# A change to a kernel

A Trainium2 kernel in Tile. Each change is traced through the code before it is run; then its result is given, and at the end why.

## The inputs

From the reference program:

~~~python
D_MODEL = 1024
BATCH = 1
SEQ = 512
DEPTH = 2
GRID_W = 64
CTX_LEN = 256
HEAD_DIM = 64
A_HEADS = 6
A_KV_HEADS = 2
WINDOW = 128
WIN_BLK = 128
B_HEADS = 4
B_QK_DIM = 32
C_HEADS = 6
NA_KH = 8
NA_KW = 16
Q_BLK = 128
N_MOD = 6
D_FF_RAW = -(-8 * D_MODEL // 3)
D_FF = -(-D_FF_RAW // 256) * 256
MIX_WIDTH = (A_HEADS + B_HEADS + C_HEADS) * HEAD_DIM
A_Q_W = A_HEADS * HEAD_DIM
A_KV_W = A_KV_HEADS * HEAD_DIM
B_QK_W = B_HEADS * 2 * B_QK_DIM
B_V_W = B_HEADS * HEAD_DIM
C_W = C_HEADS * HEAD_DIM
PROJ_WIDTH = A_Q_W + 2 * A_KV_W + 2 * B_QK_W + B_V_W + 3 * C_W
ROPE_BASE = 10000.0
LN_EPS = 1e-5
NEG_INF = -1e30
kernel_name = "hybrid_dit_parallel_head_groups"
_drawn_inputs = setup_inputs
def setup_inputs(seed: int = 0) -> dict:
    key = jax.random.key(seed)
    ks = jax.random.split(key, 24)
    f32 = jnp.float32
    beta = (8.0 * DEPTH) ** -0.25
    def nrm(k, shape, scale):
        return jax.random.normal(k, shape, f32) * scale
    return {
        "x": nrm(ks[0], (BATCH, SEQ, D_MODEL), 1.0),
        "c": nrm(ks[1], (BATCH, D_MODEL), 1.0),
        "ctx": nrm(ks[2], (BATCH, CTX_LEN, D_MODEL), 1.0),
        "c_ctx": nrm(ks[3], (D_MODEL,), 1.0),
        "w_ada": nrm(ks[4], (DEPTH, D_MODEL, N_MOD * D_MODEL), 0.5 * D_MODEL ** -0.5),
        "b_ada": nrm(ks[5], (DEPTH, N_MOD * D_MODEL), 0.02),
        "w_in": nrm(ks[6], (DEPTH, D_MODEL, PROJ_WIDTH), D_MODEL ** -0.5),
        "w_o": nrm(ks[7], (DEPTH, MIX_WIDTH, D_MODEL), beta * MIX_WIDTH ** -0.5),
        "sink": nrm(ks[8], (DEPTH, A_HEADS), 0.5),
        "lam_q1": nrm(ks[9], (DEPTH, B_QK_DIM), 0.1),
        "lam_k1": nrm(ks[10], (DEPTH, B_QK_DIM), 0.1),
        "lam_q2": nrm(ks[11], (DEPTH, B_QK_DIM), 0.1),
        "lam_k2": nrm(ks[12], (DEPTH, B_QK_DIM), 0.1),
        "subln_g": 1.0 + nrm(ks[13], (DEPTH, HEAD_DIM), 0.02),
        "na_bias": nrm(ks[14], (DEPTH, C_HEADS, 2 * NA_KH - 1, 2 * NA_KW - 1), 0.1),
        "ln1_g": 1.0 + nrm(ks[15], (DEPTH, D_MODEL), 0.02),
        "ln1_b": nrm(ks[16], (DEPTH, D_MODEL), 0.02),
        "w_ffn_in": nrm(ks[17], (DEPTH, D_MODEL, 2 * D_FF), D_MODEL ** -0.5),
        "w_ffn_out": nrm(ks[18], (DEPTH, D_FF, D_MODEL), beta * D_FF ** -0.5),
        "ln2_g": 1.0 + nrm(ks[19], (DEPTH, D_MODEL), 0.02),
        "ln2_b": nrm(ks[20], (DEPTH, D_MODEL), 0.02),
    }
def setup_inputs(seed=0):
    import zlib
    import numpy as np
    out = dict(_drawn_inputs(seed))
    spreads = {}
    factors = {'ctx': 3.431,
     'b_ada': 5.31,
     'sink': 64.0,
     'lam_q1': 8.0,
     'lam_k1': 8.0,
     'lam_q2': 8.0,
     'lam_k2': 8.0,
     'subln_g': 52.56,
     'na_bias': 64.0}
    for name, (base, spread) in spreads.items():
        noise = np.random.default_rng([zlib.crc32(name.encode()), seed]).standard_normal(out[name].shape)
        drawn = base * np.exp(spread * noise) if base else spread * noise
        out[name] = jnp.asarray(drawn.astype(out[name].dtype))
    for name, factor in factors.items():
        out[name] = (out[name] * factor).astype(out[name].dtype)
    return out
~~~

## The kernel

This version passes the check below. Parts that the changes do not touch are left out, as marked.

~~~python
import math
from contextlib import ExitStack
import numpy as np
import concourse.bass as bass
import concourse.tile as tile
from concourse import mybir
from concourse._compat import with_exitstack
F32 = mybir.dt.float32
F32R = mybir.dt.float32r
BF16 = mybir.dt.bfloat16
AF = mybir.ActivationFunctionType
ALU = mybir.AluOpType
AX = mybir.AxisListType
P = 128
D = 1024
KD = 8
SEQ = 512
CTX = 256
NT = SEQ + CTX
DEPTH = 2
DFF = 2816
KF = 22
NEG = -1e30
EPS = 1e-5
ALPHA = (2.0 * DEPTH) ** 0.25
QS = {"a": 0.125, "b": 32.0 ** -0.5, "c": 0.125}
PROJ = [("ak", 0), ("aq", 0), ("av", 0), ("aq", 1), ("aq", 2)]
# ... lines 28 to 31 left out
PROJ_COL = {"aq": 0, "ak": 384, "av": 512, "bq": 640, "bk": 896, "bv": 1152, "cq": 1408, "ck": 1792, "cv": 2176}
NPROJ = len(PROJ)
H0 = 0
G0 = 12288
VR, VSL = G0, 1536
QR, QSL = VR + 3 * VSL, 1536
KR, KSL = QR + 2 * QSL, 1536
# ... lines 39 to 41 left out
RTOT = W0 + 2 * WSL
SM = {}
# ... lines 44 to 47 left out
NSM = _c
def ffn_out_blocks(l):
    if l == 0:
        return [(f, k) for half in range(2) for f in range(KD) for k in range(11 * half, 11 * half + 11)]
    return [(f, k) for f in range(KD) for k in range(KF)]
@with_exitstack
def hybrid_dit_kernel(ctx: ExitStack, tc, xc, small, cbc, w_ada, w_in, w_o, w_fi, w_fo, cbias, rope, consts, out):
    nc = tc.nc
    cp = ctx.enter_context(tc.tile_pool(name="cp", bufs=1))
    pp = ctx.enter_context(tc.tile_pool(name="pp", bufs=3))
    tp = ctx.enter_context(tc.tile_pool(name="tp", bufs=4))
    rp = ctx.enter_context(tc.tile_pool(name="rp", bufs=3))
    st = ctx.enter_context(tc.tile_pool(name="st", bufs=16))
    dp = ctx.enter_context(tc.tile_pool(name="dp", bufs=1, space=bass.MemoryType.DRAM))
    ps = ctx.enter_context(tc.tile_pool(name="ps", bufs=1, space=bass.MemoryType.PSUM))
    R = cp.tile([P, RTOT], F32R, name="R")
    OZ = cp.tile([P, KD, NT], F32, name="OZ")
    RB = cp.tile([P, 2048], F32, name="RB")
    MK = cp.tile([P, 640], F32, name="MK")
    ident = cp.tile([P, P], F32, name="ident")
    bones = cp.tile([P, P], F32, name="bones")
    ones32 = cp.tile([P, 32], F32, name="ones32")
    mean_w = cp.tile([P, P], F32, name="mean_w")
    sm = cp.tile([P, NSM - 256], F32, name="sm")
    cs32 = cp.tile([P, KD, 32], F32, name="cs32")
    mod = [cp.tile([P, 2, 48], F32, name=f"mod{l}") for l in range(DEPTH)]
    ab = cp.tile([P, DEPTH, 2, 2, 2, KD], F32, name="ab")
    gp = cp.tile([P, DEPTH, 2, 2, KD], F32, name="gp")
    lam = cp.tile([P, DEPTH], F32, name="lam")
    nsink = cp.tile([P, 12], F32, name="nsink")
    gs = cp.tile([P, DEPTH], F32, name="gs")
    epsb = cp.tile([P, 1], F32, name="epsb")
    def G():
        return ps.tile([P, 512], F32, tag="g", name="g", bufs=2)
    def X():
        return ps.tile([P, 512], F32, tag="x", name="x", bufs=2)
    def SB():
        return ps.tile([P, 1024], F32, tag="s", name="s", bufs=2)
    x2d = dp.tile([KD, P, SEQ], F32, name="x2d")
    def T():
        return tp.tile([P, 512], F32, tag="t", name="t")
    def PT_(n=NT):
        return pp.tile([P, NT], F32, tag="P", name="P")[:, 0:n]
    def S1(n=1):
        return st.tile([P, 4], F32, tag="s", name="s")[:, 0:n]
    def smc(name, off=0, n=None):
        c, w = SM[name]
        return sm[:, c + off:c + off + (w - off if n is None else n)]
    def rows(base, stride):
        def f(k, part, c0, n):
            o = base + (2 * k + part) * stride + c0
            return R[:, o:o + n]
        return f
# ... lines 101 to 104 left out
    ADA_PROJ = {}
# ... lines 106 to 111 left out
    for n in range(NPROJ):
        chunks.append(("in", 0, n))
        chunks += [("ada", 0, c) for c in ADA_PROJ[n]]
    chunks += [("o", 0, f) for f in range(KD)]
    ada1 = 0
    for hf in range(2):
        for i in range(22 * hf, 22 * hf + 22):
            chunks.append(("fi", 0, i))
            if i >= 6 and ada1 < 48:
                chunks.append(("ada", 1, ada1))
                ada1 += 1
        for i in range(11 * hf, 11 * hf + 11):
            chunks.append(("fo", 0, i))
            if ada1 < 48 and hf == 0:
                chunks.append(("ada", 1, ada1))
                ada1 += 1
    assert ada1 == 48
    chunks += [("fo2", 0, i) for i in range(11, 22)]
    chunks += [("in", 1, i) for i in range(NPROJ)]
    chunks += [("o", 1, f) for f in range(KD)]
    chunks += [("fi", 1, i) for i in range(44)]
    chunks += [("fo", 1, i) for i in range(22)]
    src = {"ada": w_ada, "in": w_in, "o": w_o, "fi": w_fi, "fo": w_fo, "fo2": w_fo}
    pos = {c: i for i, c in enumerate(chunks)}
    wnext = {}
    _w = [c for c in chunks if c[0] != "ada"]
    for i, c in enumerate(_w[:-1]):
        wnext[c] = _w[i + 1]
    DEST = {("o", 0, 2): G0, ("o", 0, 3): EV0, ("o", 0, 4): QR, ("o", 0, 5): QR + 2048, ("o", 0, 6): QR + 4096,
            ("o", 0, 7): G0 + 2048,
            ("o", 1, 2): 8192, ("o", 1, 3): 10240, ("o", 1, 4): G0, ("o", 1, 5): QR, ("o", 1, 6): QR + 2048,
            ("o", 1, 7): QR + 4096,
            ("in", 1, 0): PT0, ("in", 1, 2): PT0 + 2048}
    for l in range(2):
        DEST.update({("fi", l, 2): PT0, ("fi", l, 3): PT0 + 2048, ("fi", l, 4): PT0 + 4096, ("fi", l, 5): EV0})
    for i in range(4):
        DEST[("fo", 1, 16 + i)] = 2048 * i
    RAW = 3
    raw = {}
    split = {}
    state = {"dma": 0, "slot": 0, "last": -1, "w": None}
    owner = {}
    def load_to(i):
        while state["dma"] < min(i, len(chunks)):
            j = state["dma"]
            kind, l, n = chunks[j]
            t = rp.tile([P, 1024], F32, tag="raw", name="raw")
            nc.sync.dma_start(out=t, in_=src[kind][l, n])
            raw[j] = t
            state["dma"] += 1
    def split_one(key):
        j = pos[key]
        kind, l, n = key
        load_to(j + 1)
        t = raw.pop(j)
        if key in DEST:
            o = DEST[key]
        else:
            o = W0 + (state["slot"] % 2) * WSL
            state["slot"] += 1
            owner[o] = key
        hi, lo = R[:, o:o + 1024], R[:, o + 1024:o + 2048]
        sc = 0.125 if kind == "in" and PROJ[n][0] in ("aq", "cq") else 1.0
        nc.scalar.activation(out=hi, in_=t, func=AF.Copy, scale=sc)
        nc.vector.scalar_tensor_tensor(out=lo, in0=t, scalar=sc, in1=hi.bitcast(F32), op0=ALU.mult, op1=ALU.subtract)
        split[key] = (o, hi, lo)
    def chunk(key, pre=True):
        j = pos[key]
        if j > state["last"]:
            state["last"] = j
        if key not in split:
            split_one(key)
        o, hi, lo = split[key]
        assert key in DEST or owner[o] == key, key
        if state["w"] != key:
            state["w"] = key
            if pre and key in wnext:
                presplit(wnext[key])
            load_to(state["last"] + 1 + RAW)
        return hi, lo
    def presplit(key):
        if key not in split and pos[key] < state["dma"] + 1 and pos[key] - state["last"] <= RAW:
            split_one(key)
    def raw_chunk(key):
        j = pos[key]
        assert j > state["last"], (key, chunks[state["last"]])
        state["last"] = j
        load_to(j + 1)
        t = raw.pop(j)
        load_to(j + RAW)
        return t
    def mm(outp, lhsT, rhs, start, stop):
        nc.tensor.matmul(out=outp, lhsT=lhsT, rhs=rhs, start=start, stop=stop)
    def gemm_step(wh, wl, kk, src_, k, c0, nn, outp, first, last):
        a, b = wh[:, kk * P:(kk + 1) * P], wl[:, kk * P:(kk + 1) * P]
        mh, ml = src_(k, 0, c0, nn), src_(k, 1, c0, nn)
        mm(outp, a, mh, first, False)
        mm(outp, a, ml, False, False)
        mm(outp, b, mh, False, last)
        return 3 * 0.2165 * nn / 512
    deferred = []
    def flush_deferred():
        while deferred:
            deferred.pop(0)()
    def weave(main, side, lead=0.0):
        tm, ts = 0.0, -lead
        side = iter(side)
        alive = True
        for q in main:
            tm += q
            while alive and ts <= tm:
                try:
                    ts += next(side)
                except StopIteration:
                    alive = False
        for _ in side:
            pass
    def drain(g):
        for _ in g:
            pass
    def ada_pe(c):
        t = raw_chunk(("ada", 0, c))
        b = G()
        for k in range(KD):
            g = k % 4
            nc.tensor.matmul(out=b[32 * g:32 * g + 32, 0:P], lhsT=cs32[:, k, :], rhs=t[:, k * P:(k + 1) * P],
                             start=(k < 4), stop=(k >= 4), tile_position=(0, 32 * g))
        a = T()[:, 0:P]
        nc.scalar.copy(out=a, in_=b[:, 0:P])
        def fin():
            nc.tensor.transpose(out=b[:, 0:P], in_=a, identity=ident)
            r = S1(2)
            nc.vector.tensor_reduce(out=r, in_=b[:, 0:P].rearrange("p (g m) -> p m g", g=4)[:, 0:2, :], axis=AX.X, op=ALU.add)
            nc.vector.tensor_scalar(out=mod[0][:, :, c], in0=r, scalar1=smc("b_ada", c, 1),
                                    scalar2=1.0 if c // 8 in (1, 4) else 0.0, op0=ALU.add, op1=ALU.add)
        return fin
    def ada_dve(c):
        t = raw_chunk(("ada", 1, c))
        for s in range(2 if c < 16 else 1):
            nc.vector.tensor_tensor_reduce(out=T().bitcast(BF16), in0=t, in1=RB[:, 1024 * s:1024 * s + 1024], scale=1.0,
                                           scalar=smc("b_ada", 48 + c, 1), op0=ALU.mult, op1=ALU.add,
                                           accum_out=mod[1][:, s, c:c + 1])
        if c in (15, 39):
            v = mod[1][:, :, c - 7:c + 1] if c == 15 else mod[1][:, 0, c - 7:c + 1]
            nc.vector.tensor_scalar(out=v, in0=v, scalar1=1.0, scalar2=None, op0=ALU.add)
    def modc(l, s, which, f):
        c = 8 * which + f
        return mod[l][:, s, c:c + 1]
    def lnp(l, which):
        return smc("ln", l * 32 + which * 8, 8)
    def make_ab(l, ln, s, ml, scx, shx):
        g, b = lnp(l, 2 * ln), lnp(l, 2 * ln + 1)
        sc = mod[ml][:, s, 8 * scx:8 * scx + 8]
        sh = mod[ml][:, s, 8 * shx:8 * shx + 8]
        nc.vector.tensor_tensor(out=ab[:, l, ln, s, 0, :], in0=g, in1=sc, op=ALU.mult)
        t = st.tile([P, 8], F32, tag="s8", name="s8", bufs=2)
        nc.vector.tensor_tensor(out=t, in0=b, in1=sc, op=ALU.mult)
        nc.vector.tensor_tensor(out=ab[:, l, ln, s, 1, :], in0=t, in1=sh, op=ALU.add)
    def make_gate(l, w):
        ns = 2 if l == 0 else 1
        c = 16 if w == 0 else 40
        nc.vector.tensor_scalar(out=gp[:, l, w, 0:ns, :], in0=mod[l][:, 0:ns, c:c + 8], scalar1=1.0 / ALPHA, scalar2=None, op0=ALU.mult)
    class Sums:
        t = None
        def get(self):
            if self.t is None:
                self.t = SB()
            return self.t
    def resid(l, w, f, s, c0, n, acc, sb):
        z = OZ[:, f, c0:c0 + n]
        nc.vector.scalar_tensor_tensor(out=z, in0=acc, scalar=gp[:, l, w, s, f:f + 1], in1=z, op0=ALU.mult, op1=ALU.add)
        q = T()[:, 0:n]
        nc.scalar.activation(out=q, in_=z, func=AF.Square)
        def sums():
            j = f % 4
            for o, v in ((0, z), (512, q)):
                nc.tensor.matmul(out=sb.get()[32 * j:32 * j + 32, o:o + n], lhsT=ones32, rhs=v,
                                 start=(f < 4), stop=(f >= 4), tile_position=(0, 32 * j))
        deferred.append(sums)
    def ln(l, w, s, c0, n, sb, last=False):
        hd = h_sq if (l == 1 and w == 0) else h_nt
        su, sq = sb.get()[:, 0:n], sb.get()[:, 512:512 + n]
        t1, t2 = T()[:, 0:n], T()[:, 0:n]
        nc.scalar.copy(out=t1, in_=su)
        nc.scalar.copy(out=t2, in_=sq)
        yield 1.2 * n / 512
        mm(su, mean_w, t1, True, True)
        mm(sq, mean_w, t2, True, True)
        m2 = T()[:, 0:n]
        nc.scalar.activation(out=m2, in_=su, func=AF.Square)
        nc.vector.tensor_tensor(out=m2, in0=sq, in1=m2, op=ALU.subtract)
        nc.vector.tensor_scalar(out=m2, in0=m2, scalar1=0.0, scalar2=EPS / ALPHA ** 2, op0=ALU.max, op1=ALU.add)
        nc.scalar.activation(out=m2, in_=m2, func=AF.Sqrt)
        rs, mr = PT_(n), PT_(n)
        nc.vector.reciprocal(out=rs, in_=m2)
        nc.vector.tensor_tensor(out=mr, in0=su, in1=rs, op=ALU.mult)
        yield 3.5 * n / 512
        for f in range(KD):
            z = OZ[:, f, c0:c0 + n]
            nc.vector.tensor_tensor(out=z, in0=z, in1=rs, op=ALU.mult)
            nc.vector.tensor_tensor(out=z, in0=z, in1=mr, op=ALU.subtract)
            if last:
                o = T()[:, 0:n]
                nc.scalar.activation(out=o, in_=z, func=AF.Identity, scale=lnp(l, 2)[:, f:f + 1], bias=lnp(l, 3)[:, f:f + 1])
                nc.sync.dma_start(out=out[f, :, c0:c0 + n], in_=o)
                yield 1.4 * n / 512
                continue
            A, B = ab[:, l, w, s, 0, f:f + 1], ab[:, l, w, s, 1, f:f + 1]
            hi, lo = hd(f, 0, c0, n), hd(f, 1, c0, n)
            t = T()[:, 0:n]
            nc.vector.tensor_scalar(out=t, in0=z, scalar1=A, scalar2=B, op0=ALU.mult, op1=ALU.add)
            nc.scalar.copy(out=hi, in_=t)
            nc.vector.tensor_tensor(out=lo, in0=t, in1=hi.bitcast(F32), op=ALU.subtract)
            if w == 0 or s == 0:
                nc.gpsimd.tensor_scalar(out=z, in0=z, scalar1=lnp(l, 2 * w)[:, f:f + 1], scalar2=lnp(l, 2 * w + 1)[:, f:f + 1],
                                        op0=ALU.mult, op1=ALU.add)
                if w == 1:
                    nc.sync.dma_start(out=x2d[f], in_=z)
            yield 2.3 * n / 512
    scr = {}
    done = set()
    def perm_q(a):
        return a.rearrange("p (r j c) -> p j r c", r=8, j=4)
    def out_q(a):
        return a.rearrange("p (j r c) -> p j r c", j=4, r=8)
    def c_order(o, i):
        i4 = i.rearrange("p (r c) -> p r c", c=64)[:, :, 8:56].rearrange("p r (t c) -> p t r c", c=16)
        ie = i.rearrange("p (r e c) -> p r e c", r=8, c=8)[:, :, 0:8:7, :]
        return ((o[:, 0:384].rearrange("p (t r c) -> p t r c", r=8, c=16), i4),
                (o[:, 384:512].rearrange("p (r e c) -> p r e c", r=8, c=8), ie))
    ev_i = [0]
    def ev_slot():
        o = EV0 + (ev_i[0] % 2) * EVSL
        ev_i[0] += 1
        return o
    vslot = {}
    v_i = [0]
    vuse = {}
    def proj(l, n, only=None, pre=True):
        kind, i = PROJ[n]
        grp, typ = kind
        key = (l, kind, i)
        wh, wl = chunk(("in", l, n), pre)
        streams = [(0, 0, SEQ)]
        if l == 0 or typ != "q":
            streams.append((1, SEQ, CTX))
        if only is not None:
            streams = [q for q in streams if q[0] in only]
        if typ == "v":
            if key not in vslot:
                vs = VR + (v_i[0] % 3) * VSL
                v_i[0] += 1
                while vuse.get(vs, 0) > 0:
                    yield None
                vuse[vs] = (6 if grp == "a" else 2) * (2 if l == 0 else 1)
                vslot[key] = vs
            vs = vslot[key]
        elif key not in scr:
            scr[key] = dp.tile([P, 2, NT], F32R, name=f"scr_{l}_{kind}_{i}")
        final = streams[-1][0] == 1 or (l == 1 and typ == "q")
        for s, c0, nn in streams:
            acc = G()[:, 0:nn]
            for k in range(KD):
                yield gemm_step(wh, wl, k, h_nt, k, c0, nn, acc, k == 0, k == KD - 1)
                if k == 3:
                    flush_deferred()
            if typ == "v":
                t = T()
                if s == 0 and grp == "c":
                    for dv, sv in c_order(t, acc):
                        nc.scalar.copy(out=dv, in_=sv)
                else:
                    nc.scalar.copy(out=t[:, 0:nn], in_=acc)
                def vfin(t=t, s=s, nn=nn, vs=vs, key=key):
                    b2 = G()
                    nk = nn // P
                    for q in range(nk):
                        nc.tensor.transpose(out=b2[:, q * P:(q + 1) * P], in_=t[:, q * P:(q + 1) * P], identity=ident)
                    k0 = 0 if s == 0 else 4
                    V = R[:, vs:vs + VSL].rearrange("p (k h t d) -> p k h t d", k=6, h=2, t=2)
                    iv = b2[:, 0:nn].rearrange("p (k h d) -> p k h d", h=2, d=64)
                    nc.scalar.copy(out=V[:, k0:k0 + nk, :, 0, :], in_=iv)
                    nc.vector.tensor_tensor(out=V[:, k0:k0 + nk, :, 1, :], in0=iv,
                                            in1=V[:, k0:k0 + nk, :, 0, :].bitcast(F32), op=ALU.subtract)
                    if s == 1:
                        done.add(key)
                deferred.append(vfin)
                continue
            eo = ev_slot()
            hi, lo = R[:, eo:eo + nn], R[:, eo + nn:eo + 2 * nn]
            sc = QS["b"] if kind == "bq" else 1.0
            if s == 0 and grp in "ab":
                o = 0 if grp == "a" else 1024
                cos, sin = RB[:, o:o + 512], RB[:, o + 512:o + 1024]
                sw = T()
                q = T()
                m = [(a + 16) % 32 if grp == "a" else a ^ 8 for a in range(32)]
                nc.vector.stream_shuffle(out=sw, in_=acc, mask=m)
                nc.vector.tensor_tensor(out=q, in0=acc, in1=cos, op=ALU.mult)
                nc.gpsimd.tensor_tensor(out=sw, in0=sw, in1=sin, op=ALU.mult)
                nc.vector.tensor_tensor(out=q, in0=q, in1=sw, op=ALU.add)
                nc.scalar.activation(out=hi, in_=q, func=AF.Copy, scale=sc)
                nc.vector.scalar_tensor_tensor(out=lo, in0=q, scalar=sc, in1=hi.bitcast(F32), op0=ALU.mult, op1=ALU.subtract)
            elif s == 0 and typ == "q":
                nc.scalar.copy(out=out_q(hi), in_=perm_q(acc))
                nc.vector.tensor_tensor(out=out_q(lo), in0=perm_q(acc), in1=out_q(hi).bitcast(F32), op=ALU.subtract)
            elif s == 0:
                for (hv, sv), (lv, _) in zip(c_order(hi, acc), c_order(lo, acc)):
                    nc.scalar.copy(out=hv, in_=sv)
                    nc.vector.tensor_tensor(out=lv, in0=sv, in1=hv.bitcast(F32), op=ALU.subtract)
            else:
                nc.scalar.activation(out=hi, in_=acc, func=AF.Copy, scale=sc)
                nc.vector.scalar_tensor_tensor(out=lo, in0=acc, scalar=sc, in1=hi.bitcast(F32), op0=ALU.mult, op1=ALU.subtract)
            nc.sync.dma_start(out=scr[key][:, :, c0:c0 + nn].bitcast(F32),
                              in_=R[:, eo:eo + 2 * nn].rearrange("p (t n) -> p t n", t=2).bitcast(F32))
        if typ != "v" and final:
            done.add(key)
        if n == 10:
            nc.vector.memset(RB[:, 1792:2048], 0.0)
    q_i, k_i = [0], [0]
    qs, ks = {}, {}
    cb_i = [0]
    cbs = {}
    def heads(l):
        out_ = []
        for h in range(6):
            out_.append(("a", h))
        for h in range(4):
            out_.append(("b", h))
        for h in range(6):
            out_.append(("c", h))
        return out_
    def needs(l, grp, h):
        if grp == "a":
            return [(l, "ak", 0), (l, "aq", h // 2)]
        return [(l, grp + "k", h // 2), (l, grp + "q", h // 2)]
    def load_head(l, grp, h):
        nq = NT if l == 0 else SEQ
        qsl = QR + (q_i[0] % 2) * QSL
        q_i[0] += 1
# ... lines 452 to 454 left out
        if grp == "b":
# ... lines 456 to 459 left out
            Q = R[:, qsl:qsl + 2 * NT].rearrange("p (m n) -> p m n", m=2)
            K = R[:, ksl:ksl + 2 * NT].rearrange("p (m n) -> p m n", m=2)
# ... lines 462 to 471 left out
        if grp == "c" or h % 3 == 0:
            ksl = KR + (k_i[0] % 2) * KSL
            k_i[0] += 1
            K = R[:, ksl:ksl + 2 * NT].rearrange("p (m n) -> p m n", m=2)
# ... lines 476 to 484 left out
    def load_bias(l, h):
        o = (cb_i[0] % 2) * 768
        cb_i[0] += 1
        cbs[(l, h)] = o
        nc.sync.dma_start(out=RB[:, o:o + 768], in_=cbias[l, h])
    class Unit:
        pass
    def attn(l):
# ... lines 493 to 505 left out
        def load_upto(i, force):
            while loaded[0] <= min(i, len(hl) - 1):
                g, h = hl[loaded[0]]
                ok = all(x in done for x in needs(l, g, h))
                if not ok:
                    return False
                load_head(l, g, h)
                loaded[0] += 1
            return True
        def scores(u):
            PF = u.S = SB()
# ... lines 517 to 533 left out
            K = [R[:, ksl + e * NT:ksl + (e + 1) * NT] for e in range(2)]
# ... lines 535 to 540 left out
            if g == "a":
                w = list(range(max(b - 1, 0), min(b + 1, 3) + 1))
                W = P * len(w)
# ... lines 544 to 565 left out
        def rowmax(u):
            u.P = PT_()
            u.sum = S1()
            u.nm = S1()
            sv = u.S[:, u.sp:u.sp + u.n]
            if u.grp == "b":
                nc.vector.tensor_reduce(out=u.nm, in_=sv, axis=AX.X, op=ALU.max, negate=True)
                return
            ov = u.P[:, 0:u.n]
            if isinstance(u.mask, tuple):
                t, o, sd = u.mask
                half = u.n // 2
                mv = t[:, o:o + half].rearrange("p (t n) -> p t n", t=1)
                mv = bass.AP(tensor=mv.tensor, offset=mv.offset, ap=[list(mv.ap[0]), [sd, 2], [1, half]])
                sv = sv.rearrange("p (t n) -> p t n", t=2)
                ov = ov.rearrange("p (t n) -> p t n", t=2)
            else:
                mv = u.mask
            init = 3.0e38
            u.ne = u.n
            if u.grp == "a":
                init = nsink[:, l * 6 + u.h:l * 6 + u.h + 1]
                nc.gpsimd.tensor_copy(out=u.P[:, u.n:u.n + 1], in_=init)
                u.ne = u.n + 1
            nc.vector.tensor_tensor_reduce(out=ov, in0=sv, in1=mv, scale=-1.0, scalar=init, op0=ALU.add, op1=ALU.min,
                                           accum_out=u.nm)
        def expo(u):
            if u.grp == "b":
                nc.scalar.activation(out=u.P[:, 0:u.n], in_=u.S[:, u.sp:u.sp + u.n], func=AF.Exp, bias=u.nm, accum_out=u.sum)
            else:
                pv = u.P[:, 0:u.ne]
                nc.scalar.activation(out=pv, in_=pv, func=AF.Exp, scale=-1.0, bias=u.nm, accum_out=u.sum)
        def norm(u, prev):
            r = S1()
            nc.vector.reciprocal(out=r, in_=u.sum)
            pv = u.P[:, 0:u.n]
            if u.grp != "b":
                nc.vector.tensor_scalar(out=pv, in0=pv, scalar1=r, scalar2=None, op0=ALU.mult)
                return
            if u.m == 0:
                u.r = r
                return
            c1 = S1()
            nc.vector.tensor_tensor(out=c1, in0=r, in1=lam[:, l:l + 1], op=ALU.mult)
            nc.vector.tensor_scalar(out=pv, in0=pv, scalar1=c1, scalar2=None, op0=ALU.mult)
            nc.vector.scalar_tensor_tensor(out=pv, in0=prev.P[:, 0:u.n], scalar=prev.r, in1=pv, op0=ALU.mult, op1=ALU.subtract)
        PT = R[:, PT0:PT0 + 6144].rearrange("p (t k q) -> p t k q", t=2, k=6)
        def transp(u):
            k = u.kts
            if len(k) == 4 and k[1] - k[0] == 1:
                grps = [(0, 4, None)]
            elif len(k) == 2:
                grps = [(0, 2, 1)]
            elif len(k) == 6:
                grps = [(0, 3, 1), (3, 3, 1)]
            else:
                nw = len(k) - 2
                grps = [(0, nw, k[1] - k[0]), (nw, 2, 1)]
            qc = slice(u.b * P, (u.b + 1) * P)
            los = []
            bk = None
            for i0, n, sd in grps:
                if bk is None or len(k) > 4:
                    bk, off = X(), 0
                iv = bk[:, off:off + n * P]
                for i in range(n):
                    nc.tensor.transpose(out=iv[:, i * P:(i + 1) * P], in_=u.P[:, (i0 + i) * P:(i0 + i + 1) * P], identity=ident)
                off += n * P
                ovs = []
                for t in range(2):
                    if sd is None:
                        base = PT[:, t, k[i0]:k[i0] + 1, qc]
                        ov = bass.AP(tensor=base.tensor, offset=base.offset,
                                     ap=[list(base.ap[0]), [(k[2] - k[0]) * 512, 2], [512, 2], [1, P]])
                    else:
                        ov = PT[:, t, k[i0]:k[i0] + sd * (n - 1) + 1:sd, qc]
                    ovs.append(ov)
                if sd is None:
                    iv = iv.rearrange("p (a k q) -> p a k q", a=2, k=2)
                else:
                    iv = iv.rearrange("p (k q) -> p k q", q=P)
                nc.scalar.copy(out=ovs[0], in_=iv)
                los.append((ovs[1], iv, ovs[0]))
            return los
        def transp_lo(los):
            for o, iv, h in los:
                nc.vector.tensor_tensor(out=o, in0=iv, in1=h.bitcast(F32), op=ALU.subtract)
        def av(u):
            g, h = u.grp, u.h
            if g == "a":
                vs, hh = vslot[(l, "av", 0)], h // 3
                ot = h // 2
            elif g == "b":
                vs, hh = vslot[(l, "bv", h // 2)], h % 2
                ot = 3 + h // 2
            else:
                vs, hh = vslot[(l, "cv", h // 2)], h % 2
                ot = 5 + h // 2
            vuse[vs] -= 1
            V = R[:, vs:vs + VSL].rearrange("p (k h d) -> p k h d", k=6, h=2)
            ab_ = X()
            pieces = []
            if u.s == 1:
                nq = 256
                for i in range(2):
                    pieces.append((4 + i, PT[:, :, i, 0:256], ab_[:, 0:256]))
            else:
                nq = 512
                for kt in (4,):
                    pieces.append((kt, PT[:, :, kt, :], ab_[:, :]))
                for kt in range(4):
                    if g == "a":
                        q0, q1 = max(kt - 1, 0) * P, (min(kt + 1, 3) + 1) * P
                        pieces.append((kt, PT[:, :, kt, q0:q1], ab_[:, q0:q1]))
                    elif g == "b":
                        pieces.append((kt, PT[:, :, kt, :], ab_[:, :]))
                    elif kt < 3:
                        pieces.append((kt, PT[:, :, kt, kt * P:(kt + 2) * P], ab_[:, kt * P:(kt + 2) * P]))
                    else:
                        pieces.append((kt, PT[:, :, kt, :].rearrange("p t (b q) -> p t b q", q=P)[:, :, 0:4:3, :],
                                       ab_[:, :].rearrange("p (b q) -> p b q", q=P)[:, 0:4:3, :]))
            if u.s == 0:
                pieces.append((5, PT[:, :, 5, :], ab_[:, :]))
            for i, (kt, pv, ov) in enumerate(pieces):
                for t in range(2):
                    mm(ov, V[:, kt, hh, :], pv[:, t], i == 0 and t == 0, i == len(pieces) - 1 and t == 1)
            a = 64 * (h % 2)
            t = T()
            nc.scalar.copy(out=t[0:64, 0:nq], in_=ab_[64:128, 0:nq])
            o = OZ[a:a + 64, ot, (0 if u.s == 0 else SEQ):(SEQ if u.s == 0 else NT)]
            i0, i1 = ab_[0:64, 0:nq], t[0:64, 0:nq]
            if g == "c" and u.s == 0:
                o, i0, i1 = perm_q(o), out_q(i0), out_q(i1)
            nc.vector.tensor_tensor(out=o, in0=i0, in1=i1, op=ALU.add)
            ocount[(l, ot)] = ocount.get((l, ot), 0) + 1
            if ocount[(l, ot)] == (4 if l == 0 else 2):
                if ot == 4:
                    b_norm()
                    odone[(l, 3)] = odone[(l, 4)] = True
                elif ot != 3:
                    odone[(l, ot)] = True
        def b_norm():
            for k in (3, 4):
                for c0, n in ((0, SEQ),) + (((SEQ, CTX),) if l == 0 else ()):
                    q = T()[:, 0:n]
                    bb = X()[:, 0:n]
                    z = OZ[:, k, c0:c0 + n]
                    nc.scalar.activation(out=q, in_=z, func=AF.Square)
                    nc.tensor.matmul(out=bb, lhsT=bones, rhs=q, start=True, stop=True)
                    nc.scalar.activation(out=q, in_=bb, func=AF.Sqrt, scale=1.0 / 64, bias=epsb)
                    nc.vector.reciprocal(out=q, in_=q)
                    nc.vector.tensor_tensor(out=z, in0=z, in1=q, op=ALU.mult)
        N = len(units)
        def get(i):
            return units[i] if 0 <= i < N else None
        def prep(u):
            hi_ = hidx[(u.grp, u.h)]
            if u.first:
                while not load_upto(hi_, True):
                    yield "need"
            else:
                load_upto(hi_ + 1, False)
            scores(u)
        yield from prep(units[0])
        for ti in range(N + 3):
            u, u1, u2, u3, nx = get(ti), get(ti - 1), get(ti - 2), get(ti - 3), get(ti + 1)
            if u is not None:
                rowmax(u)
                expo(u)
            yield "fill"
            if nx is not None:
                yield from prep(nx)
            else:
                att["s_done"] = u is None
            if u3 is not None and u3.lastb:
                g, h = u3.grp, u3.h
                vk = (l, g + "v", 0 if g == "a" else h // 2)
                while vk not in done:
                    yield "need"
                av(u3)
            los = []
            if u2 is not None and not (u2.grp == "b" and u2.m == 0):
                los = transp(u2)
            transp_lo(los)
            if u1 is not None:
                norm(u1, u2)
            yield "fill"
    def n_fills(l):
        return 2 * ((6 if l == 0 else 4) * (6 + 8 + 6) + 3)
    def conv_o(l, k):
        for c0, n in ((0, SEQ),) + (((SEQ, CTX),) if l == 0 else ()):
            z = OZ[:, k, c0:c0 + n]
            hi, lo = o_l[l](k, 0, c0, n), o_l[l](k, 1, c0, n)
            b = k in (3, 4)
            sc = gs[:, l:l + 1] if b else 1.0
            nc.scalar.activation(out=hi, in_=z, func=AF.Identity if b else AF.Copy, scale=sc)
            nc.vector.scalar_tensor_tensor(out=lo, in0=z, scalar=sc, in1=hi.bitcast(F32), op0=ALU.mult, op1=ALU.subtract)
        if l == 0:
            nc.sync.dma_start(out=OZ[:, k, :], in_=xc[k])
        else:
            nc.sync.dma_start(out=OZ[:, k, 0:SEQ], in_=x2d[k])
    def wo_first(l, s, c0, nn, sb):
        make_gate(l, 0)
        conv = 0
        act = []
        nf = 0
        while nf < KD or act:
            while conv < KD and odone.get((l, conv)):
                conv_o(l, conv)
                conv += 1
            while len(act) < 2 and nf < KD:
                wh, wl = chunk(("o", l, nf), nf < KD - 1)
                act.append([nf, 0, G()[:, 0:nn], wh, wl])
                nf += 1
            a = next((q for q in act if q[1] < conv), None)
            if a is None:
                yield None
                continue
            f, k, acc, wh, wl = a
            yield gemm_step(wh, wl, k, o_l[l], k, c0, nn, acc, k == 0, k == KD - 1)
            if k == 3:
                flush_deferred()
            a[1] += 1
            if a[1] == KD:
                act.remove(a)
                resid(l, 0, f, s, c0, nn, acc, sb)
        flush_deferred()
    def wo_second(l, s, c0, nn, sb):
        for f in range(KD):
            wh, wl = chunk(("o", l, f), False)
            acc = G()[:, 0:nn]
            for k in range(KD):
                yield gemm_step(wh, wl, k, o_l[l], k, c0, nn, acc, k == 0, k == KD - 1)
                if k == 3:
                    flush_deferred()
            resid(l, 0, f, s, c0, nn, acc, sb)
            if f < 2:
                split_one(("fi", l, f))
        flush_deferred()
    def pair(l, pr, q, streams, ada=None, pre=(True, True)):
        hs = h_nt if l == 0 else h_sq
        g = g_l[l]
        ts = {}
        for gu in range(2):
            key = ("fi", l, 2 * pr + gu)
            wh, wl = chunk(key, pre[gu])
            both = SB() if len(streams) == 2 else G()
            for i, (s, c0, nn) in enumerate(streams):
                acc = both[:, 512 * i:512 * i + nn]
                for k in range(KD):
                    yield gemm_step(wh, wl, k, hs, k, c0, nn, acc, k == 0, k == KD - 1)
                    if k == 3:
                        flush_deferred()
                if gu == 0:
                    t = T()[:, 0:nn]
                    ts[c0] = t
                    nc.scalar.activation(out=t, in_=acc, func=AF.Silu)
                else:
                    t = ts[c0]
                    nc.vector.tensor_tensor(out=t, in0=t, in1=acc, op=ALU.mult)
                    hi, lo = g(q, 0, c0, nn), g(q, 1, c0, nn)
                    nc.scalar.copy(out=hi, in_=t)
                    nc.vector.tensor_tensor(out=lo, in0=t, in1=hi.bitcast(F32), op=ALU.subtract)
            if ada is not None:
                ada()
    def ffn_out(l, kind, base, fs, k0, per, streams, res, ada=None):
        g = g_l[l]
        prev = None
        for f in fs:
            both = SB() if len(streams) == 2 else G()
            bs = [(c0, nn, both[:, 512 * i:512 * i + nn]) for i, (c0, nn) in enumerate(streams)]
            for k in range(per):
                ci, bo = divmod(base + f * per + k, 8)
                if kind is None:
                    wh, wl = chunk(("fo", l, ci), False)
                else:
                    wh, wl = chunk((kind, l, ci), (kind, ci) != ("fo2", 21))
                if ada is not None and ci != prev:
                    prev = ci
                    ada()
                for c0, nn, b in bs:
                    yield gemm_step(wh, wl, bo, g, k0 + k, c0, nn, b, k == 0, k == per - 1)
                if k == 4:
                    flush_deferred()
            for s, c0, nn, sb in res:
                acc = next(b[:, c0 - m0:c0 - m0 + nn] for m0, mn, b in bs if m0 <= c0 < m0 + mn)
                if sb is not None:
                    resid(l, 1, f, s, c0, nn, acc, sb)
                else:
                    z = OZ[:, f, c0:c0 + nn]
                    nc.vector.scalar_tensor_tensor(out=z, in0=acc, scalar=gp[:, l, 1, s, f:f + 1], in1=z,
                                                   op0=ALU.mult, op1=ALU.add)
        if res[0][3] is not None:
            flush_deferred()
    att = {"s_done": False}
    odone = {}
    ocount = {}
# ... lines 863 to 900 left out
    with ExitStack():
# ... lines 902 to 908 left out
        nc.vector.memset(mean_w, 1.0 / 32768)
        nc.vector.memset(epsb, EPS)
        nc.vector.memset(bones, 0.0)
        nc.vector.memset(bones[0:64, 0:64], 1.0)
        nc.vector.memset(bones[64:128, 64:128], 1.0)
        nc.scalar.activation(out=cs32[:, :, 0:2], in_=smc("cT").rearrange("p (k s) -> p k s", s=2), func=AF.Silu)
        nc.vector.tensor_scalar(out=nsink, in0=smc("sink"), scalar1=-1.0, scalar2=None, op0=ALU.mult)
        for l in range(DEPTH):
            lam_init = 0.8 - 0.6 * math.exp(-0.3 * l)
            e = []
            for q in range(2):
                d = S1()
                tt = lamv[:, 256 + 32 * (2 * l + q):288 + 32 * (2 * l + q)]
                o = l * 128 + q * 64
                nc.vector.tensor_tensor_reduce(out=tt, in0=lamv[:, o:o + 32], in1=lamv[:, o + 32:o + 64], scale=1.0, scalar=0.0,
                                               op0=ALU.mult, op1=ALU.add, accum_out=d)
                x = S1()
                nc.scalar.activation(out=x, in_=d, func=AF.Exp)
                e.append(x)
            nc.vector.tensor_tensor(out=lam[:, l:l + 1], in0=e[0], in1=e[1], op=ALU.subtract)
            nc.vector.tensor_scalar(out=lam[:, l:l + 1], in0=lam[:, l:l + 1], scalar1=lam_init, scalar2=None, op0=ALU.add)
            nc.vector.tensor_scalar(out=gs[:, l:l + 1], in0=smc("subg", l, 1), scalar1=1.0 - lam_init, scalar2=None, op0=ALU.mult)
        L0 = [(0, 0, SEQ), (1, SEQ, CTX)]
        for k in range(KD):
            f1 = ada_pe(k)
            f2 = ada_pe(8 + k)
            x = PT_()
            nc.sync.dma_start(out=x, in_=xc[k])
            f1()
            f2()
            for s, c0, nn in L0:
                A, B = modc(0, s, 1, k), modc(0, s, 0, k)
                hi, lo = h_nt(k, 0, c0, nn), h_nt(k, 1, c0, nn)
                t = T()[:, 0:nn]
                nc.vector.tensor_scalar(out=t, in0=x[:, c0:c0 + nn], scalar1=A, scalar2=B, op0=ALU.mult, op1=ALU.add)
                nc.scalar.copy(out=hi, in_=t)
                nc.vector.tensor_tensor(out=lo, in0=t, in1=hi.bitcast(F32), op=ALU.subtract)
# ... lines 946 to 948 left out
        def main0():
            for n in range(NPROJ):
                yield from proj(0, n)
                for c in ADA_PROJ[n]:
                    deferred.append(ada_pe(c))
                    yield 0.75
            flush_deferred()
            yield from wo_first(0, 0, 0, SEQ, sa)
        total = NPROJ * 36 * 0.2165 + 32 * 0.75 + 8.0
        run_attention(0, main0(), total, 20.0)
        nc.sync.dma_start(out=RB, in_=cbc)
        nc.scalar.activation(out=RB, in_=RB, func=AF.Silu)
        for s in range(2):
            make_ab(0, 0, s, 0, 4, 3)
        make_gate(0, 1)
        weave(wo_second(0, 1, SEQ, CTX, sb_), ln(0, 0, 0, 0, SEQ, sa))
        def lag_pairs(l, a, b, sums):
            def first():
                for pr in range(3):
                    yield from pair(l, pr, pr, [a], pre=(True, pr < 2))
            weave(first(), ln(l, 0, b[0], b[1], b[2], sums))
            for pr in range(3):
                drain(pair(l, pr, pr, [b], pre=(False, False)))
        ada_n = [0]
        def ada_next():
            if ada_n[0] < 48:
                ada_dve(ada_n[0])
                ada_n[0] += 1
# ... lines 977 to 989 left out
        def first1():
            for n in range(4):
                yield from proj(1, n, (0,))
        weave(first1(), ln(0, 1, 1, SEQ, CTX, sb_))
        sa, sb_ = Sums(), Sums()
        def main1():
            yield from proj(1, 0, (1,), False)
            yield from proj(1, 2, (1,), False)
            for n in range(4, NPROJ):
                yield from proj(1, n)
            flush_deferred()
            yield from wo_first(1, 0, 0, 256, sa)
# ... lines 1002 to 1040 left out
    tiles = []
# ... lines 1042 to 1059 left out
def _blocks(w, order):
    K, F = w.shape
    b = w.reshape(K // P, P, F // P, P).transpose(2, 0, 1, 3)
    fs = np.array([o[0] for o in order])
    ks = np.array([o[1] for o in order])
    b = b[fs, ks]
    return np.ascontiguousarray(b.reshape(len(order) // 8, 8, P, P).transpose(0, 2, 1, 3)).reshape(len(order) // 8, P, 1024)
def kernel(**inputs):
# ... lines 1068 to 1084 left out
    def put(name, v):
        c, w = SM[name]
        small[:, c:c + w] = v.reshape(v.shape[0], w) if v.shape[0] == P else np.broadcast_to(v.reshape(1, w), (P, w))
# ... lines 1088 to 1100 left out
    for name, v in ins:
        v = np.ascontiguousarray(v)
        arrays[f"in_{name}_dram"] = v
        args.append(nc.dram_tensor(f"in_{name}_dram", v.shape, mybir.dt.from_np(v.dtype), kind="ExternalInput").ap())
    args.append(nc.dram_tensor("out_0_dram", (KD, P, SEQ), F32, kind="ExternalOutput").ap())
# ... lines 1106 to 1111 left out
~~~

## The check

Each version is built for the chip and then run in the instruction-level simulator with its race detector on. The run must end, and the outputs must be finite and agree with the reference within bounds. A version can fail by a data race, a semaphore race, a deadlock, NaN or inf, wrong values, a read of memory that it has not written, or a refusal by the build. The simulator fills memory that was never written with NaN and refuses most reads of bytes that still belong to an earlier tile. Tile gives a tile its slot at its first write; tiles of one tag take their slots in the order in which the code first writes them, while other ready work may be reordered; a deadlock over slots is found when the kernel is built. The race detector takes semaphore waits and drains, with what follows from them, as order. Queue order serves between TensorE's matmuls and transposes, except in the row-tile case below; on another engine it does not order a compute instruction's write after an earlier compute instruction's read, whatever the distance. It also counts as data races, when nothing orders them, two engines on one PSUM bank and 32-partition quadrant, reads included; two matmuls from different row tiles of one tiling mode into one bank and quadrant; and two Pool instructions in which different Q7 cores both read or both write the same 16 partitions, the cores being counted from each operand's start partition. A wait on an engine's compute instruction covers its earlier compute instructions. Most reads of SBUF or PSUM bytes last written under another tensor's name are refused, padding included.

## Change 1, to the kernel above

~~~diff
--- before.py
+++ after.py
@@ -254,6 +254,12 @@
         if c in (15, 39):
             v = mod[1][:, :, c - 7:c + 1] if c == 15 else mod[1][:, 0, c - 7:c + 1]
             nc.vector.tensor_scalar(out=v, in0=v, scalar1=1.0, scalar2=None, op0=ALU.add)
+    def rsqrt(o, v, t):
+        nc.scalar.activation(out=o, in_=v, func=AF.Sqrt)
+        nc.vector.reciprocal(out=o, in_=o)
+        nc.vector.scalar_tensor_tensor(out=t, in0=v, scalar=-0.5, in1=o, op0=ALU.mult, op1=ALU.mult)
+        nc.vector.tensor_tensor(out=t, in0=t, in1=o, op=ALU.mult)
+        nc.vector.scalar_tensor_tensor(out=o, in0=t, scalar=1.5, in1=o, op0=ALU.add, op1=ALU.mult)
     def modc(l, s, which, f):
         c = 8 * which + f
         return mod[l][:, s, c:c + 1]
@@ -301,9 +307,8 @@
         nc.scalar.activation(out=m2, in_=su, func=AF.Square)
         nc.vector.tensor_tensor(out=m2, in0=sq, in1=m2, op=ALU.subtract)
         nc.vector.tensor_scalar(out=m2, in0=m2, scalar1=0.0, scalar2=EPS / ALPHA ** 2, op0=ALU.max, op1=ALU.add)
-        nc.scalar.activation(out=m2, in_=m2, func=AF.Sqrt)
         rs, mr = PT_(n), PT_(n)
-        nc.vector.reciprocal(out=rs, in_=m2)
+        rsqrt(rs, m2, mr)
         nc.vector.tensor_tensor(out=mr, in0=su, in1=rs, op=ALU.mult)
         yield 3.5 * n / 512
         for f in range(KD):
@@ -712,8 +717,9 @@
                     z = OZ[:, k, c0:c0 + n]
                     nc.scalar.activation(out=q, in_=z, func=AF.Square)
                     nc.tensor.matmul(out=bb, lhsT=bones, rhs=q, start=True, stop=True)
-                    nc.scalar.activation(out=q, in_=bb, func=AF.Sqrt, scale=1.0 / 64, bias=epsb)
-                    nc.vector.reciprocal(out=q, in_=q)
+                    v, t = PT_(n), PT_(n)
+                    nc.scalar.activation(out=v, in_=bb, func=AF.Identity, scale=1.0 / 64, bias=epsb)
+                    rsqrt(q, v, t)
                     nc.vector.tensor_tensor(out=z, in0=z, in1=q, op=ALU.mult)
         N = len(units)
         def get(i):
~~~

### Trace

**Step 1. The diff by hunk.**
- Hunk 1 adds `rsqrt(o, v, t)`: one ScalarE Sqrt, a VectorE reciprocal, and three VectorE ops that refine o with scratch t. It allocates nothing itself.
- Hunk 2, in `ln`: the Sqrt no longer overwrites `m2`. `rs, mr = PT_(n), PT_(n)` stays, and `mr` serves as scratch before its real value is written. Pool `pp`, tag "P", three slots.
- Hunk 3, in `b_norm` inside `attn`: two new tiles `v, t = PT_(n), PT_(n)` per pass, tag "P". `v` is written by a ScalarE Identity from `bb` (PSUM tag "x", two slots), then `rsqrt(q, v, t)` runs.

**Step 2. The arithmetic of rsqrt.** With o = v^-1/2 approximately, t = -0.5·v·o, then t·o = -0.5·v·o², then (t + 1.5)·o. That is one Newton step with the correct sign. In `scalar_tensor_tensor`, `op0` joins in0 and scalar, and `op1` joins in1: (t + 1.5)·o. It closes as correct. `v` is positive: `m2` is at least EPS/ALPHA², and `bb`/64 + EPS is positive too. All operands are SBUF fp32 starting at partition 0, so their start quadrants agree. In-place elementwise use has exact overlap.

**Step 3. The ln hunk.** Who writes `mr` before it is read? The third line of `rsqrt` writes t = `mr` with in0 `m2` and in1 `rs`, then it is read. First writes occur as `rs` (Sqrt), then `mr`, the order of the calls. Afterwards `tensor_tensor(out=mr, in0=su, in1=rs)` overwrites it on VectorE; Tile supplies the dependency. `m2` is now kept until the scratch line, which needs no further slot: `t1`, `t2`, `m2` use three of the four slots of tag "t", and the next T comes in the per-f loop. The number of P tiles is the same as before, two. Nothing stands against this hunk.

**Step 4. Where b_norm runs.** `av` calls it when `ocount[(l, 4)]` reaches 4 at l = 0, or 2 at l = 1, that is, on the last block of the last B head. `heads(l)` lists six "a", four "b", then six "c". So while `u3` is that last B unit, `u2`, `u1` and `u` are C units: there are six C heads with several blocks each, so all three exist. Part of `attn`'s unit setup (lines 493 to 505) is left out; the printed list and the index formula of `n_fills` (6 + 8 + 6 units per block) fit this order.

**Step 5. Which P tiles are live at that tick?** The order inside one trip of `for ti in range(N + 3)`:
1. `rowmax(u)` with `u.P = PT_()`, then `expo(u)`.
2. `prep(nx)`, which takes an SB tile and no P.
3. `av(u3)`, hence `b_norm`.
4. `transp(u2)`, which reads `u.P` of `u2`.
5. `norm(u1, u2)`, which writes `u1.P`.

At point 3 three P tiles are outstanding: `u2.P` has its transposes still to come, `u1.P` its norm and later transposes, and `u.P` everything after its expo. Older tiles, `u3.P` included, were last read in earlier trips. Count: 3 live, `bufs=3`. None is free for `v`.

**Step 6. Can v get a slot by reordering?** The question is whether `transp(u2)`, later in the code, may run ahead and release `u2.P`. `u2` is a C unit, so the skip for `u.m == 0` of group "b" does not apply. Its transposes need `bk, off = X(), 0`, a tile of tag "x", and `X()` has `bufs=2`. Tiles of one tag are first written in code order, so this X tile comes after every `bb = X()` of `b_norm`.

First pass, k = 3, c0 = 0: `bb0` is written by the `bones` matmul. Its only reader is now `nc.scalar.activation(out=v, in_=bb, ...)`, the first write of `v0`. `v0` waits for a P slot, so `bb0` keeps its X slot.

At l = 0 there are four passes (two k, two streams). `bb1` may take the other X slot once `ab_` of `av` is released, and its reader is the write of `v1`, which queues behind `v0` and `t0` in tag "P". `bb2` needs one of these two slots, and gets neither. The X tile of `transp(u2)` comes after `bb3`, so it cannot be placed.

**Step 7. The cycle.** `v0` needs the release of `u2.P`; `u2.P` needs its transposes; these need an X slot after `bb3`; that needs the release of `bb0`; and `bb0` is released only by the write of `v0`. Could a different P tile be released instead? `u1.P` needs its transposes in the next trip, whose X tile is still later; `u.P` later again. Both lie behind the same X queue. At l = 1, with two passes, `bb0` and `bb1` fill both X slots and the same cycle holds.

Did the earlier form have this edge? There `bb` was read by a Sqrt into `q`, a T tile with four slots, so `bb` was released without P. The new edge from tag "x" to tag "P" is what closes the loop.

**Step 8. Remaining places.** `q` is a T tile, live through `rsqrt` and the final multiply; the T tile in `av` is released by its add, so tag "t" is not the obstacle. `epsb` is written at setup and is a legal per-partition bias, with an immediate scale, for Identity on ScalarE reading PSUM. SBUF does not grow, since both tags and their tile sizes exist already. The values written would be right if the schedule existed.

**Step 9. Weighing.** The ln hunk and the arithmetic hold. The B normalisation takes two tiles from a three-slot tag at a point where three attention tiles are live, and the only way to release one runs through an X queue that the new tile itself holds. This does not depend on timing, and Tile finds a deadlock over slots while building. The forecast is a deadlock, first met in layer 0 after the last B head.

Verdict before the run: it deadlocks (chance of passing: 4 in 100).

### Result

The version deadlocked.

~~~text
DeadlockException: Deadlock detected!
Tile P_3854 (needed by I-3856, InstActivation from kernel.py::721) is waiting for a slot of tag 'P' (without tag= or offset=, a tile's tag is its name) of pool 'pp' (bufs=3); all of that tag's slots are held by P_3753, P_3797, P_3829.
Tile x_3877 (needed by I-3879, InstMatmult from kernel.py::719) is waiting for a slot of tag 'x' (without tag= or offset=, a tile's tag is its name) of pool 'ps' (bufs=2); all of that tag's slots are held by x_3851, x_3864.
Tile s_3953 (needed by I-3954, InstMatmult from kernel.py::204) is waiting for a slot of tag 's' (without tag= or offset=, a tile's tag is its name) of pool 'ps' (bufs=2); all of that tag's slots are held by s_3837, s_3929.
Tile g_4094 (needed by I-4095, InstMatmult from kernel.py::204) is waiting for a slot of tag 'g' (without tag= or offset=, a tile's tag is its name) of pool 'ps' (bufs=2); all of that tag's slots are held by g_3786, g_4059.
Tile raw_4323 (needed by I-4324, InstDMACopy from kernel.py::159) is waiting for a slot of tag 'raw' (without tag= or offset=, a tile's tag is its name) of pool 'rp' (bufs=3); all of that tag's slots are held by raw_3806, raw_4092, raw_4319.
If the tiles on a line above must be live at the same time, raise bufs= for their tag or give some of them another tag.
  line 1112, in kernel: with _tile.TileContext(nc) as tc:
~~~

## Trying a fix

Steps 5 to 7 found this: P_3854, line 721, is `v` of the first pass, refused by P_3753, P_3797 and P_3829; x_3877, line 719, is the third `bb`, behind x_3851 and x_3864. The repair must refine each `bb` without new slots; tag "t" may also hold deferred tiles.

~~~diff
--- before.py
+++ after.py
@@ -718,7 +718,6 @@
                     nc.scalar.activation(out=q, in_=z, func=AF.Square)
                     nc.tensor.matmul(out=bb, lhsT=bones, rhs=q, start=True, stop=True)
-                    v, t = PT_(n), PT_(n)
-                    nc.scalar.activation(out=v, in_=bb, func=AF.Identity, scale=1.0 / 64, bias=epsb)
-                    rsqrt(q, v, t)
+                    nc.scalar.activation(out=bb, in_=bb, func=AF.Identity, scale=1.0 / 64, bias=epsb)
+                    rsqrt(q, bb, bb)
                     nc.vector.tensor_tensor(out=z, in0=z, in1=q, op=ALU.mult)
         N = len(units)
~~~

`bb` now waits for no P slot, and `rsqrt` last reads `v` in the operation that first writes `t`, so one buffer serves both. Each VectorE operation has one PSUM input, writes are fp32 with exact overlap, and the next matmul starts afresh. `bb` and `q` are held longer, but only behind ready operations. The remaining risks are a left-out schedule around `ln` and an in-place PSUM rule; both look small. Chance of passing: 90 in 100.

The patched version passed the check.

The build and the simulator run confirm that the deadlock is gone; the patched version was not run on a chip. The patch cures the fault and keeps the Newton step. It gives up early release of each `bb`. "must refine each `bb` without new slots" is too strong: slots freed without a later X tile would serve. "one PSUM input" is at most one: `reciprocal` has none. The `ln` hunk was not tested alone.

## Why change 1 failed

The rule comes from the stated check: a tile gets its slot at its first write, and tiles of one tag are first written in code order. A wait for one tag can therefore hold a slot of another, and the two waits can close a ring.

Before the change, the Sqrt read `bb` into `q`, a T tile already held. Each `bb` was thus released without a P slot, and the X tile of `transp(u2)` could follow.

On a chip. The build stops while the instructions are being ordered, so no program exists and nothing reaches a chip.

The trace in hindsight. The forecast was right. Steps 5 to 7 decided it, and they hold for layer 0. The message confirms step 6: a third `bones` matmul waits, and layer 1 has only two passes (two k, one stream), so the stop is in layer 0, as step 9 says. Step 4 rested partly on left-out unit setup; three held P slots fit its order. Step 7's claim for l = 1 was never reached. Step 8's remark that the values would be right was not run for the failing version, but the patched version computes the same formula in `bb` and `q`, and its values passed.

To carry over. When the last read of a tile is redirected into a newly allocated tile of another tag, count that tag's live tiles at that point. If no slot of it is free, check that one can be released without a later tile of the first tag that must itself wait for the slot still held.
